# A change to a kernel

A Trainium2 kernel in raw Bass. Each change is traced through the code before it is run; then its result is given, and at the end why.

## The inputs

From the reference program:

~~~python
D_MODEL = 1024
BATCH = 1
SEQ = 512
DEPTH = 1
GRID_W = 64
CTX_LEN = 256
D_A = 1024
HEAD_A = 64
N_HEADS_A = D_A // HEAD_A
DECAY_LORA = 64
ICLR_LORA = 64
GATE_LORA = 128
N_DIR = 2
D_B = 512
POOL_WINDOWS = (2, 4, 8, 16)
POOL_GROUP = D_B // len(POOL_WINDOWS)
N_BRANCH = 2
PEER_HEADS = 8
PEER_NKEYS = 128
PEER_EXPERTS = PEER_NKEYS * PEER_NKEYS
PEER_QDIM = 256
PEER_HALF = PEER_QDIM // 2
PEER_TOPK = 16
PEER_BLOCK = 128
RMS_EPS = 1e-6
GN_EPS = 64e-5
L2_EPS = 1e-12
SHIFT_COLS = 3 * D_A + N_DIR * DECAY_LORA + N_DIR * ICLR_LORA + GATE_LORA
IN_COLS = SHIFT_COLS + D_B + N_BRANCH * D_MODEL
kernel_name = 'hybrid_rwkv7_pool_peer_dit_block'
_drawn_inputs = setup_inputs
def setup_inputs(seed: int = 0) -> dict:
    key = jax.random.key(seed)
    ks = list(jax.random.split(key, 32))
    L, D = DEPTH, D_MODEL
    def nrm(i, shape, scale):
        return jax.random.normal(ks[i], shape, jnp.float32) * scale
    return {
        'x': nrm(0, (BATCH, SEQ, D), 1.0),
        'c': nrm(1, (BATCH, D), 1.0),
        'ctx': nrm(2, (BATCH, CTX_LEN, D), 1.0),
        'c_ctx': nrm(3, (D,), 1.0),
        'w_mod': nrm(4, (L, D, 6 * D), 0.5 * D ** -0.5),
        'b_mod': nrm(5, (L, 6 * D), 0.02),
        'g_pre_mix': 1.0 + nrm(6, (L, D), 0.05),
        'g_post_mix': 1.0 + nrm(7, (L, D), 0.05),
        'g_pre_ffn': 1.0 + nrm(8, (L, D), 0.05),
        'g_post_ffn': 1.0 + nrm(9, (L, D), 0.05),
        'w_in': nrm(10, (L, D, IN_COLS), D ** -0.5),
        'b_gate': nrm(11, (L, N_BRANCH * D), 0.02),
        'mu_shift': jax.random.uniform(ks[12], (L, SHIFT_COLS), jnp.float32),
        'w0': jax.random.uniform(ks[13], (L, N_DIR, D_A), jnp.float32, -6.0, -1.0),
        'w2': nrm(14, (L, N_DIR, DECAY_LORA, D_A), 0.1 * DECAY_LORA ** -0.5),
        'a0': nrm(15, (L, N_DIR, D_A), 0.1),
        'a2': nrm(16, (L, N_DIR, ICLR_LORA, D_A), 0.1 * ICLR_LORA ** -0.5),
        'g2': nrm(17, (L, GATE_LORA, D_A), GATE_LORA ** -0.5),
        'k_k': 0.85 + nrm(18, (L, D_A), 0.05),
        'k_a': 1.0 + nrm(19, (L, D_A), 0.05),
        'r_k': nrm(20, (L, D_A), 0.1),
        'ln_x_w': 1.0 + nrm(21, (L, D_A), 0.05),
        'ln_x_b': nrm(22, (L, D_A), 0.02),
        'w_a_out': nrm(23, (L, D_A, D), D_A ** -0.5),
        'w_pool': nrm(24, (L, len(POOL_WINDOWS), POOL_GROUP, POOL_GROUP), POOL_GROUP ** -0.5),
        'pool_scale': 1.0 + nrm(25, (L, D_B), 0.05),
        'w_b_out': nrm(26, (L, D_B, D), D_B ** -0.5),
        'w_o': nrm(27, (L, D, D), D ** -0.5),
        'peer_wq': nrm(28, (L, D, PEER_HEADS * PEER_QDIM), D ** -0.5),
        'peer_keys': nrm(29, (L, PEER_HEADS, 2, PEER_NKEYS, PEER_HALF), PEER_HALF ** -0.5),
        'peer_u': nrm(30, (L, PEER_EXPERTS, D), D ** -0.5),
        'peer_v': nrm(31, (L, PEER_EXPERTS, D), D ** -0.5),
    }
def setup_inputs(seed=0):
    import zlib
    import numpy as np
    out = dict(_drawn_inputs(seed))
    spreads = {}
    factors = {'g_post_ffn': 3.79, 'b_gate': 3.617, 'w2': 5.135, 'ln_x_b': 3.492}
    for name, (base, spread) in spreads.items():
        noise = np.random.default_rng([zlib.crc32(name.encode()), seed]).standard_normal(out[name].shape)
        drawn = base * np.exp(spread * noise) if base else spread * noise
        out[name] = jnp.asarray(drawn.astype(out[name].dtype))
    for name, factor in factors.items():
        out[name] = (out[name] * factor).astype(out[name].dtype)
    return out
~~~

## The kernel

This version passes the check below. Parts that the changes do not touch are left out, as marked.

~~~python
import itertools
import numpy as np
import concourse.bass as bass
from concourse import mybir
from contextlib import ExitStack
FP32 = mybir.dt.float32
F32R = mybir.dt.float32r
U32 = mybir.dt.uint32
ALU = mybir.AluOpType
ACT = mybir.ActivationFunctionType
AX = mybir.AxisListType
P = 128
# ... lines 13 to 15 left out
T = CTX + SEQ
# ... lines 17 to 20 left out
NDIR = 2
CHUNK = 64
NC = T // CHUNK
CC = CTX // CHUNK
NE = NDIR * NC // 2
# ... lines 26 to 43 left out
RC_K = RC_A + NDIR * T
RC_B = RC_K + NDIR * T
RC_V = RC_B + NDIR * T
RC_EC = RC_V + NDIR * T
RC_BO = RC_EC + NDIR * NC
# ... lines 49 to 67 left out
def build(nc, x, ctx_in, c_in, gvec_in, wmod, wrow_in, wlora_in, wpair_in, pvec_in, lora_in, wz_in, wpool_in,
# ... lines 69 to 81 left out
    with top:
# ... lines 83 to 107 left out
        with ExitStack() as late, ExitStack() as split, ExitStack() as route:
# ... lines 109 to 115 left out
            s_wa, s_g, s_wo, s_x, s_wq = ([sem(late, f"{n}{b}_loaded") for b in range(2)] for n in ("wa", "gate", "wo", "x", "wq"))
# ... lines 117 to 124 left out
def front(nc, sb, sem, g):
# ... lines 126 to 129 left out
    with ExitStack() as st:
# ... lines 131 to 140 left out
        (s_gv, s_xc, s_xx, s_id, s_scz, s_th, s_si, s_sc, s_sel, s_mm, s_mr, s_col, s_mod, s_ssq, s_ms, s_std, s_rs, s_xa, s_xd,
         s_t, s_hfc, s_hfx, s_hi, s_lo, s_ch) = (sem(st, n) for n in (
# ... lines 143 to 151 left out
        with nc.Block() as block:
# ... lines 153 to 177 left out
            def _(act):
# ... lines 179 to 193 left out
                for k in range(KT):
                    act.wait_ge(s_mod, k // 2 + 1)
                    act.wait_ge(s_t, k + 1)
# ... lines 197 to 205 left out
            def _(dve):
# ... lines 207 to 222 left out
                def ready(b):
                    C = slice(2 * b, 2 * b + 2)
# ... lines 225 to 262 left out
            def _(pe):
# ... lines 264 to 281 left out
                def turned(k):
# ... lines 283 to 289 left out
                    tr.then_inc(s_t, 1)
# ... lines 291 to 294 left out
                turned(0)
                turned(1)
                columns(0)
                columns(1)
                for b in range(2, NB):
                    product(b)
                    turned(2 * b - 2)
                    columns(b)
                    turned(2 * b - 1)
                turned(KT - 2)
                turned(KT - 1)
def project(nc, sb, sem, g):
# ... lines 307 to 313 left out
    with ExitStack() as st:
# ... lines 315 to 326 left out
        ex = sb(st, "ex", [P, NDIR, NC, CHUNK + 1])
# ... lines 328 to 333 left out
        cm = sb(st, "cm", [P, NC, CHUNK])
# ... lines 335 to 345 left out
        rr = rec[:, RC_R:RC_A].rearrange("p (d c s) -> p d c s", d=NDIR, c=NC - CC)
        ra = rec[:, RC_A:RC_K].rearrange("p (d c s) -> p d c s", d=NDIR, c=NC)
        kb = rec[:, RC_K:RC_V].rearrange("p (d c w s) -> p d c w s", d=NDIR, c=NC // 2, w=4)
        rk, rb = kb[:, :, :, 0:4:3, :], kb[:, :, :, 1:3, :]
# ... lines 350 to 353 left out
        FIELDS = {"r": (RC_R, RC_A), "a": (RC_A, RC_K), "kb": (RC_K, RC_V), "v": (RC_V, RC_EC),
# ... lines 355 to 358 left out
        (s_pv, s_c, s_vec, s_hi, s_lo, s_z, s_zc, s_sh, s_zs, s_li, s_gi, s_l0, s_lt, s_af, s_ld, s_ex, s_sq, s_n2, s_mx, s_ln, s_rn,
         s_g, s_gc, s_l1, s_at, s_kf, s_vr, s_u, s_kk, s_bk, s_bm, s_bo, s_ec, s_r, s_a, s_k, s_t, s_b, s_ch) = (sem(st, n) for n in (
# ... lines 361 to 384 left out
        with nc.Block() as block:
            @block.sync
            def _(sp):
# ... lines 388 to 417 left out
                for j in range(NPAIR + 1):
# ... lines 419 to 438 left out
                    if j:
                        sp.wait_ge(s_a, 2 * j)
# ... lines 441 to 445 left out
                    if j:
                        sp.wait_ge(s_k, 2 * j)
                        sp.wait_ge(s_b, 2 * j)
                        stored("kb", j - 1)
# ... lines 450 to 457 left out
            def _(pool):
                pool.memset(ex[:, :, :, 0:1], 1.0).then_inc(s_c, 1)
                pool.memset(hc[:, :], -0.5 * DECAY_C).then_inc(s_c, 1)
                pool.memset(cm[:, :, :], 1.0).then_inc(s_c, 1)
                pool.wait_ge(s_c, 3)
                pool.memset(cm[:, :, 0:1], 0.0).then_inc(s_c, 1)
            @block.scalar
            def _(act):
# ... lines 466 to 520 left out
                def turned(j):
# ... lines 522 to 533 left out
                H, L = slice(64, P), slice(0, 64)
# ... lines 535 to 542 left out
                act.wait_ge(s_c, 4)
                for j in range(NPAIR):
# ... lines 545 to 562 left out
                    turned(j)
# ... lines 564 to 567 left out
            def _(dve):
# ... lines 569 to 588 left out
                def parts(d):
                    return ((slice(0, NC), lambda a: chunks(a)),) if d == 0 else tuple(
                        (slice(a // CHUNK, (a + m) // CHUNK), lambda t, a=a, m=m: chunks(t[:, a:a + m])[:, ::-1, ::-1]) for a, m in SEG)
# ... lines 592 to 602 left out
                def unit(j):
                    dve.wait_ge(s_rn, j + 1)
                    if j:
                        dve.wait_ge(s_t, 3 * j)
                    dve.scalar_tensor_tensor(uk[:, :], zs[:, j % 2, 1, :], col(j, KK), rn[:, :], ALU.mult, ALU.mult).then_inc(s_u, 1)
                def keys(j):
                    k = zs[:, j % 2, 1, :]
                    for d in range(NDIR):
                        dve.wait_ge(s_kf, 2 * j + d + 1)
                        for C, view in parts(d):
                            o = chunks(kf[:, d, :])[:, C, :]
                            dve.tensor_tensor(o, o, view(k), ALU.mult).then_inc(s_kk, 1)
                    dve.wait_ge(s_kk, 3 * j + 3)
                    if j:
                        dve.wait_ge(s_bm, j)
                    ch(dve.tensor_tensor(tb[:, :], kf[:, 0, CTX:T], kf[:, 1, CTX:T][:, ::-1], ALU.add))
                    dve.scalar_tensor_tensor(tb[:, :], tb[:, :], col(j, HRK), zs[:, j % 2, 0, CTX:T], ALU.mult, ALU.mult).then_inc(s_bk, 1)
                def queries(j):
# ... lines 621 to 623 left out
                    for d in range(NDIR):
                        dve.wait_ge(s_ex, 4 * j + 2 * d + 1)
                        dve.tensor_tensor(rr[:, d, :, :], r[:, ::-1, ::-1] if d else r, ex[:, d, CC:NC, 1:CHUNK + 1],
                                          ALU.mult).then_inc(s_r, 1)
                def keys_out(j):
                    if j:
                        dve.wait_ge(s_st["kb"], 16 * j)
# ... lines 631 to 639 left out
                def removal(j):
# ... lines 641 to 643 left out
                    for d in range(NDIR):
                        for i, (C, view) in enumerate(parts(d)):
                            ins = dve.scalar_tensor_tensor(ra[:, d, C, :], view(uk), -1.0, ex[:, d, C, 0:CHUNK], ALU.mult, ALU.mult)
                            ins.then_inc(s_a, 1) if i + 1 == len(parts(d)) else ch(ins)
                def addition(j):
                    for d in range(NDIR):
                        for C, view in parts(d):
                            o = chunks(al[:, j % 2, d, :])[:, C, :]
                            dve.scalar_tensor_tensor(o, o, 1.0, view(uk), ALU.add, ALU.mult).then_inc(s_t, 1)
                    if j:
                        dve.wait_ge(s_st["kb"], 16 * j)
                    for d in range(NDIR):
                        dve.wait_ge(s_t, 3 * j + 1 + 2 * d)
# ... lines 657 to 681 left out
                for dst, src, m, o in ((HMU, slice(PV_MU, PV_MU + 3), 0.5, 0.0), (OMU, slice(PV_MU, PV_MU + 3), -1.0, 1.0),
                                       (HW, slice(PV_W0, PV_W0 + 4), 0.5, 0.0), (HKA, slice(PV_KA, PV_KA + 1), 0.5, 0.0),
                                       (OKA, slice(PV_KA, PV_KA + 1), -0.5, 1.0), (HRK, slice(PV_RK, PV_RK + 1), 0.5, 0.0)):
# ... lines 685 to 691 left out
                dve.wait_ge(s_c, 4)
# ... lines 693 to 697 left out
                for j in range(NPAIR + 1):
# ... lines 699 to 702 left out
                    if j:
                        unit(j - 1)
                        keys(j - 1)
# ... lines 706 to 726 left out
            def _(pe):
# ... lines 728 to 736 left out
                def lora(j, i, done):
                    for d in range(NDIR):
                        R = slice(64 * d, 64 * d + 64)
# ... lines 740 to 776 left out
def pools(nc, sb, sem, g):
# ... lines 778 to 782 left out
    with ExitStack() as st:
# ... lines 784 to 807 left out
        with nc.Block() as block:
# ... lines 809 to 874 left out
            def _(dve):
# ... lines 876 to 884 left out
                def pooled(i):
# ... lines 886 to 889 left out
                    R, C = slice(PAD, PAD + ROWS), slice(PAD, PAD + GRID_W)
# ... lines 891 to 964 left out
def invert(nc, sb, sem, g):
# ... lines 966 to 973 left out
    with ExitStack() as st:
# ... lines 975 to 981 left out
        ab = xb[:, :, :].rearrange("p u t -> p (u t)").rearrange("p (r i d c s) -> p r i d c s", r=2, i=2, d=NDIR, c=NC)
# ... lines 983 to 997 left out
        (s_c, s_t, s_tc, s_ri, s_ric, s_inv, s_rx, s_rxc, s_rt, s_rtc, s_y, s_yc, s_z, s_zc, s_xs, s_ch, s_gy) = (
# ... lines 999 to 1005 left out
        quarter = lambda p, b: slice(64 * p + HB * b, 64 * p + HB * b + HB)
        PARTS = ((0, 0, 8, 0), (1, 0, 8, 1), (2, 8, 4, 0), (6, 8, 4, 1))
        with nc.Block() as block:
            @block.gpsimd
            def _(pool):
                made = 0
                def done(ins):
                    nonlocal made
                    made += 1
                    ins.then_inc(s_c, 1)
                    pool.wait_ge(s_c, made)
# ... lines 1017 to 1025 left out
            def _(sp):
                def pair(j):
                    if j >= 2:
                        sp.wait_ge(s_t, 4 * (j - 1))
                    sp.dma_start(ab[:, j % 2, 0, :, :, :], record[j, :, RC_A:RC_K].rearrange(
                        "p (d c s) -> p d c s", d=NDIR, c=NC)).then_inc(s_ab[j % 2], 16)
# ... lines 1032 to 1081 left out
            def _(act):
# ... lines 1083 to 1107 left out
                def products(b, i):
                    j = NG * b + i
                    for r, (c, e0, n, h) in enumerate(PARTS):
                        act.wait_ge(s_t, 4 * j + r + 1)
                        act.activation(ts[:, b, i, e0:e0 + n, h, :], bank[c][:, 0:n * CHUNK].rearrange(
                            "p (e t) -> p e t", e=n), ACT.Copy).then_inc(s_tc, 1)
# ... lines 1114 to 1142 left out
                act.wait_ge(s_c, 8)
# ... lines 1144 to 1181 left out
            def _(dve):
# ... lines 1183 to 1195 left out
                dve.wait_ge(s_c, 8)
# ... lines 1197 to 1223 left out
            def _(pe):
# ... lines 1225 to 1234 left out
                def products(b, i):
                    j = NG * b + i
                    pe.wait_ge(s_ab[j % 2], 32 * (j // 2) + 32)
                    for r in (0, 2):
                        (c0, e0, n, _), (c1, _, _, _) = PARTS[r:r + 2]
                        if j:
                            pe.wait_ge(s_tc, 4 * (j - 1) + r + 2)
                        for x in range(n):
                            cp, d = divmod(e0 + x, 2)
                            for p in range(2):
                                for h, c in enumerate((c0, c1)):
                                    R = slice(64 * h, 64 * h + 64)
# ... lines 1247 to 1249 left out
                                    if x == n - 1 and p == 1:
                                        mm.then_inc(s_t, 1)
                def turned_in(b, n):
                    if n == 0:
                        pe.wait_ge(s_tc, 4 * NG * b + 4 * NG)
# ... lines 1255 to 1259 left out
                def turned_out(b):
                    pe.wait_ge(s_inv, b + 1)
                    pe.wait_ge(s_tc, 4 * NPAIR)
# ... lines 1263 to 1279 left out
                        mm.then_inc(s_rt, 1)
                def inner(b, r):
                    if r == 0:
                        pe.wait_ge(s_rxc, 16 * b + 16)
                        pe.wait_ge(s_rtc, 8 * b + 8)
                    tu = flat(ts[:, b, :, :, :, :])
                    if r >= 3:
                        pe.wait_ge(s_yc, 12 * b + 2 * (r - 2))
                    for u in range(16):
                        for p in range(2):
                            mm = pe.matmul(bank[r % 3][quarter(p, 1), HB * u:HB * u + HB], tu[quarter(p, 0), 16 * r + u, HB:CHUNK],
                                           xy[quarter(p, 0), 16 * r + u, :], start=True, stop=True)
                    mm.then_inc(s_y, 1)
                def corner(b, r):
                    if r == 0:
                        pe.wait_ge(s_ric, 32)
                    pe.wait_ge(s_yc, 12 * b + 2 * (r + 1))
                    if r >= 3:
                        pe.wait_ge(s_zc, 12 * b + 2 * (r - 2))
                    for u in range(16):
                        for p in range(2):
                            mm = pe.matmul(bank[4 + r % 3][quarter(p, 0), HB * u:HB * u + HB], xy[quarter(p, 1), 16 * r + u, :],
                                           xb[quarter(p, 1), 16 * r + u, HB:CHUNK], start=True, stop=True)
                    mm.then_inc(s_z, 1)
                for i in range(NG):
                    products(0, i)
                    gate(i)
                for n in range(16):
                    turned_in(0, n)
                for i in range(NG):
                    products(1, i)
                    gate(4 + 2 * i)
                    gate(5 + 2 * i)
                for n in range(16):
                    turned_in(1, n)
                    if n % 4 == 3:
                        gate(12 + n // 4)
                gate(16)
                turned_out(0)
                gate(17)
                gate(18)
                for r in range(6):
                    inner(0, r)
                    if r % 2:
                        gate(19 + r // 2)
                for r in range(6):
                    corner(0, r)
                    if r % 2:
                        gate(22 + r // 2)
                for m in range(25, NZ):
                    gate(m)
                turned_out(1)
                for r in range(6):
                    inner(1, r)
                for r in range(6):
                    corner(1, r)
def scan(nc, sb, sem, g):
    ident, bank, o_hi, o_lo, record, x_dram = (g[k] for k in ("ident", "bank", "o_hi", "o_lo", "record", "x_dram"))
    XC = NC - CC
    NL = NE * XC // NC
    NS = NC - 2
    with ExitStack() as st:
        kb = sb(st, "lkb", [P, NDIR, NC // 2, 4, CHUNK])
        var = sb(st, "lvar", [P, 4, NDIR, NC, CHUNK])
        lv, la = var[:, 0, :, :, :], var[:, 1, :, :, :]
        lr = (var[:, 2, :, CC:NC, :], var[:, 3, :, CC:NC, :])
        dkb = var[:, 0:2, :, :, :].rearrange("p q d c s -> p (q d c s)").rearrange("p (d c w s) -> p d c w s", d=NDIR, c=NC // 2, w=4)
        ec = sb(st, "ec", [P, 2, NDIR, NC])
        bg = sb(st, "bg", [P, 2, SEQ])
        pv = sb(st, "pv2", [P, PV_N])
        xs = sb(st, "xs", [P, NE, 2, CHUNK])
        ka = sb(st, "ka", [P, NE, 2, CHUNK])
        kr = sb(st, "kbt_rkb", [P, NE, 2, 2, 2, CHUNK])
        vp = sb(st, "vt_pw", [P, NE, 2, 2, CHUNK])
        ra = sb(st, "rhs_a", [P, NE, 2, 2, CHUNK])
        pa = sb(st, "pw_a", [P, NE, 2, CHUNK])
        nn, mt, hs = (sb(st, n, [P, NC, NDIR, HEAD]) for n in ("nn", "mtr", "hst"))
        gg = sb(st, "gg", [P, 2, NL // 2, NDIR, CHUNK])
        y = sb(st, "y", [P, 2 * XC // 2, HEAD])
        of = sb(st, "of", [P, SEQ])
# ... lines 1360 to 1370 stand in the diff
             "y_turned", "y_taken", "readout_ready", "o_hi_made", "o_lo_made", "dve_chain_c"))
        s_lr, s_le = (s_lr0, s_lr1), (s_le0, s_le1)
        HALF = (slice(0, 64), slice(64, P))
# ... lines 1374 to 1379 stand in the diff
            @block.sync
            def _(sp):
# ... lines 1382 to 1389 stand in the diff
                sp.dma_start(xs[:, :, :, :], x_dram[0].rearrange("p (e h t) -> p e h t", e=NE, h=2)).then_inc(s_x, 16)
                for j in range(1, NPAIR + 1):
                    if j < NPAIR:
                        if j:
                            sp.wait_ge(s_t, 12 * j)
                        sp.dma_start(lv, field(j, RC_V)).then_inc(s_lv, 16)
                        if j >= 2:
                            sp.wait_ge(s_d, j - 1)
                        sp.dma_start(ec[:, j % 2, :, :], record[j, :, RC_EC:RC_BO].rearrange("p (d c) -> p d c", d=NDIR)).then_inc(s_le[j % 2], 16)
                        if j:
# ... lines 1400 to 1406 stand in the diff
                        if j >= 2:
                            sp.wait_ge(s_gc, 8 * (j - 1))
                        sp.dma_start(lr[j % 2], queries(j)).then_inc(s_lr[j % 2], 16)
                        if j:
                            sp.wait_ge(s_pw, 6 * j)
                        sp.dma_start(xs[:, :, :, :], x_dram[j].rearrange("p (e h t) -> p e h t", e=NE, h=2)).then_inc(s_x, 16)
                    if j:
                        if j >= 2:
                            sp.wait_ge(s_o, j - 1)
                        sp.dma_start(bg[:, :, :], record[j - 1, :, RC_BO:].rearrange("p (q t) -> p q t", q=2)).then_inc(s_bg, 16)
                        sp.dma_start(pv[:, :], g["pvec_in"][j - 1]).then_inc(s_bg, 16)
                    if j == 1:
                        for b in range(2):
                            sp.dma_start(g["wraw"][:, b, :, :], g["wa_in"][b].rearrange("p (k n) -> p k n", k=KT)).then_inc(g["s_wa"][b], 16)
                            sp.dma_start(g["wor"][:, b, :], g["wo_in"][b]).then_inc(g["s_wo"][b], 16)
                            sp.dma_start(g["gr"][:, b, 0, :], g["ga_dram"][b]).then_inc(g["s_g"][b], 16)
                            sp.dma_start(g["gr"][:, b, 1, :], g["gb_dram"][b]).then_inc(g["s_g"][b], 16)
                            sp.dma_start(g["xt"][:, b, :], g["x"][0, b * P:(b + 1) * P, :]).then_inc(g["s_x"][b], 16)
                sp.wait_ge(s_ol, NPAIR)
                for b in range(2):
                    sp.wait_ge(g["s_wa"][b], 16)
                    sp.wait_ge(g["s_wo"][b], 16)
                    sp.wait_ge(g["s_g"][b], 32)
                    sp.wait_ge(g["s_x"][b], 16)
            @block.gpsimd
            def _(pool):
                made = 0
                def done(ins):
                    nonlocal made
                    made += 1
                    ins.then_inc(s_c, 1)
                    pool.wait_ge(s_c, made)
                for m in (mge, mgt, mgr):
                    done(pool.memset(m[:, :], 1.0))
                for R in HALF:
                    done(pool.affine_select(out=mge[R, :], in_=mge[R, :], compare_op=ALU.is_ge, fill=0.0, base=0,
                                            pattern=[[1, CHUNK]], channel_multiplier=-1))
                    done(pool.affine_select(out=mgt[R, :], in_=mgt[R, :], compare_op=ALU.is_gt, fill=0.0, base=0,
                                            pattern=[[1, CHUNK]], channel_multiplier=-1))
                    done(pool.affine_select(out=mgr[R, :], in_=mgr[R, :], compare_op=ALU.is_ge, fill=0.0, base=CHUNK - 1,
                                            pattern=[[-1, CHUNK]], channel_multiplier=-1))
                done(pool.tensor_tensor(i2[:, :], ident[:, 0:64], ident[:, 64:P], ALU.add))
                for j in range(NPAIR):
# ... lines 1450 to 1455 stand in the diff
                            pool.wait_ge(s_a, 2 * NR * j + 2 * NR)
                        else:
                            pool.wait_ge(s_t, 12 * j + 3)
                        wide = e[:, d, :].rearrange("p (c w) -> p c w", w=2).unsqueeze(3).broadcast_to((P, NC // 2, 2, CHUNK))
                        for w in (slice(0, 4, 3), slice(1, 3)):
                            pool.tensor_tensor(dkb[:, d, :, w, :], kb[:, d, :, w, :], wide, ALU.mult).then_inc((s_kp, s_bp)[d], 1)
                    if j:
                        pool.wait_ge(s_h, NS * j)
                    pool.tensor_tensor(mt[:, :, :, :], i2[:, :].unsqueeze(1).unsqueeze(1).broadcast_to((P, NC, NDIR, HEAD)),
                                       e.rearrange("p d c -> p c d").unsqueeze(3).broadcast_to((P, NC, NDIR, HEAD)),
                                       ALU.mult).then_inc(s_d, 1)
            @block.scalar
            def _(act):
                def turn(j, n):
                    act.wait_ge(s_t, 12 * j + n + 1)
                    src = bank[2 + n % 3][:, :].rearrange("p (e h k) -> p e h k", e=4, h=2)
                    if n < 3:
                        for p in range(2):
                            act.activation(vp[HALF[p], 4 * n:4 * n + 4, p, :, :], src[HALF[p], :, :, :], ACT.Copy).then_inc(s_tc, 1)
                    elif n < 6:
                        act.activation(ra[:, 4 * (n - 3):4 * (n - 3) + 4, :, 1, :], src, ACT.Copy).then_inc(s_tc, 1)
                    else:
                        d, m = divmod(n - 6, 3)
                        src = bank[2 + n % 3][:, :].rearrange("p (e c h k) -> p e c h k", e=2, c=2, h=2)
                        for i in range(2):
                            act.activation(kr[:, 4 * m + 2 * i + d, :, :, 0, :], src[:, i, :, :, :], ACT.Copy).then_inc(s_tc, 1)
                def front(j):
                    for n in range(6):
                        turn(j, n)
                    values(j, 0)
                    values(j, 1)
                    for n in range(6, 12):
                        turn(j, n)
                def values(j, r):
                    act.wait_ge(s_kv, 3 * j + r + 1)
                    act.activation(ra[:, 4 * r:4 * r + 4, :, 0, :], bank[r % 2][:, :].rearrange(
                        "p (e h v) -> p e h v", e=4, h=2), ACT.Copy).then_inc(s_kvc, 1)
                def updates(j):
                    for r, (c0, n) in enumerate(((0, 4), (4, 2))):
                        for p in range(2):
                            act.wait_ge(s_n, 4 * j + 2 * r + p + 1)
                            act.activation(nn[:, 2 * c0 + p:2 * (c0 + n):2, :, :], bank[p][:, 0:n * 2 * HEAD].rearrange(
                                "p (c d v) -> p c d v", c=n, d=2), ACT.Copy).then_inc(s_nc, 1)
                def weighted(j, r):
                    act.wait_ge(s_pw, 6 * j + r + 1)
                    src = bank[2 + r % 3][:, :].rearrange("p (e h q k) -> p e h q k", e=2, h=2, q=2)
                    for p in range(2):
                        act.activation(vp[HALF[1 - p], 2 * r:2 * r + 2, p, :, :], src[HALF[1 - p], :, :, 0, :], ACT.Copy).then_inc(s_pwc, 1)
                    if r < 2:
                        act.activation(pa[:, 2 * r:2 * r + 2, :, :], src[:, :, :, 1, :], ACT.Copy).then_inc(s_pa0, 1)
                def taken(j):
                    act.wait_ge(s_y, j + 1)
                    act.activation(y[:, :, :].rearrange("p a v -> p (a v)"), bank[6][:, :], ACT.Copy).then_inc(s_yc, 1)
                def squared(j):
                    act.wait_ge(s_cen, j + 1)
                    act.activation(ysq[:, :, :], y[:, :, :], ACT.Square).then_inc(s_sq, 1)
                def rooted(j):
                    act.wait_ge(s_var, j + 1)
                    act.activation(ym[:, 1, :], ym[:, 1, :], ACT.Sqrt).then_inc(s_std, 1)
                def raised(j):
                    act.wait_ge(s_o, j + 1)
                    act.activation(o_hi[:, j, :], of[:, :], ACT.Copy).then_inc(s_oh, 1)
                front(0)
                for j in range(NPAIR):
                    if j:
                        taken(j - 1)
                    weighted(j, 0)
                    weighted(j, 1)
                    values(j, 2)
                    weighted(j, 2)
                    weighted(j, 3)
                    if j:
                        squared(j - 1)
                    weighted(j, 4)
                    weighted(j, 5)
                    if j:
                        rooted(j - 1)
                    updates(j)
                    if j:
                        raised(j - 1)
# ... lines 1536 to 1542 left out
            def _(dve):
                ch = Chain(dve, s_ch)
                dve.wait_ge(s_c, 10)
                def masked(j, n):
                    for h in range(2):
                        dve.wait_ge(s_a, 8 * j + 2 * n + h + 1)
                        if n % 2 == 0:
                            e0, m = (0, 8) if n == 0 else (8, 4)
                            dve.tensor_tensor(ka[:, e0:e0 + m, h, :], bank[h][:, 0:m * CHUNK].rearrange("p (e t) -> p e t", e=m),
                                              mgt[:, :].unsqueeze(1).broadcast_to((P, m, CHUNK)), ALU.mult).then_inc(s_am, 1)
# ... lines 1553 to 1555 left out
                        for d in range(NDIR):
                            b = src[:, d, :, :, :]
                            dve.tensor_tensor(kr[:, e0 + d:e0 + 4:2, :, h, 1, :], b[:, :, :, ::-1] if d else b,
                                              (mge, mgr)[d][:, :].unsqueeze(1).unsqueeze(1).broadcast_to((P, 2, 2, CHUNK)),
                                              ALU.mult).then_inc(s_am, 1)
                def middle(j):
                    dve.wait_ge(s_d, j + 1)
                    for p in range(2):
                        dve.wait_ge(s_m, 6 * j + p + 1)
                        o = mt[:, p:CC:2, :, :]
                        dve.tensor_tensor(o, bank[(2, 5)[p]][:, 0:HEAD * CC].rearrange("q (c d v) -> q c d v", c=CC // 2, d=2), o,
                                          ALU.add).then_inc(s_mc, 1)
                    for r in range(2):
                        c0 = CC + 4 * r
                        for p in range(2):
                            dve.wait_ge(s_m, 6 * j + 2 * r + p + 3)
                            src = bank[MG[r][p]][:, :].rearrange("p (c d w) -> p c d w", c=2, d=2)
                            o = mt[:, c0 + p:c0 + 4:2, :, :]
                            dve.tensor_tensor(o, src[:, :, :, 0:HEAD], o, ALU.add).then_inc(s_mc, 1)
                            for d in range(NDIR):
                                own = lr[j % 2][:, d, 4 * r + p:4 * r + 4:2, :]
                                dve.tensor_tensor(gg[:, p, 2 * r:2 * r + 2, d, :], src[:, :, d, HEAD:], own[:, :, ::-1] if d else own,
                                                  ALU.add).then_inc(s_gc, 1)
                def step(j, c):
                    dve.wait_ge(s_h, NS * j + c)
                    dve.tensor_tensor(hs[:, c + 1, :, :], bank[5][:, 128 * (c % 2):128 * (c % 2) + 128].rearrange(
                        "p (d v) -> p d v", d=2), nn[:, c, :, :], ALU.add).then_inc(s_hs, 1)
                def weights(j, r):
                    if j < NPAIR:
                        dve.wait_ge(s_pwc, 12 * j + 2 * r + 2)
                        dve.tensor_copy(pa[:, 2 * r:2 * r + 2, :, :], bank[2 + r % 3][:, :].rearrange(
                            "p (e h q k) -> p e h q k", e=2, h=2, q=2)[:, :, :, 1, :]).then_inc(s_pa1, 1)
                def readout(j):
                    dve.wait_ge(s_yc, j + 1)
                    dve.tensor_tensor(y[:, :, :].rearrange("p a v -> p (a v)"), y[:, :, :].rearrange("p a v -> p (a v)"),
                                      bank[7][:, :], ALU.add).then_inc(s_ys, 1)
                    dve.wait_ge(s_ys, j + 1)
                    ch(dve.tensor_reduce(ym[:, 0, :], y[:, :, :], AX.X, ALU.add))
                    ch(dve.tensor_scalar(ym[:, 0, :], ym[:, 0, :], 1.0 / HEAD, None, ALU.mult))
                    wide = lambda i: ym[:, i, :].unsqueeze(2).broadcast_to((P, XC, HEAD))
                    ch(dve.tensor_tensor(y[:, :, :], y[:, :, :], wide(0), ALU.subtract))
                    dve.sem_inc(s_cen, 1)
                    weights(j + 1, 2)
                    weights(j + 1, 3)
                    dve.wait_ge(s_sq, j + 1)
                    ch(dve.tensor_reduce(ym[:, 1, :], ysq[:, :, :], AX.X, ALU.add))
                    ch(dve.tensor_scalar(ym[:, 1, :], ym[:, 1, :], 1.0 / HEAD, GN_EPS, ALU.mult, ALU.add))
                    dve.sem_inc(s_var, 1)
                    weights(j + 1, 4)
                    weights(j + 1, 5)
                    dve.wait_ge(s_std, j + 1)
                    ch(dve.reciprocal(ym[:, 2, :], ym[:, 1, :]))
                    dve.tensor_tensor(y[:, :, :], y[:, :, :], wide(2), ALU.mult).then_inc(s_yn, 1)
                def gated(j):
                    dve.wait_ge(s_yt, j + 1)
                    dve.wait_ge(s_bg, 32 * j + 32)
                    dve.scalar_tensor_tensor(ysq[:, :, :].rearrange("p a v -> p (a v)"), bank[4][:, :], pv[:, PV_LNW:PV_LNW + 1],
                                             bg[:, 0, :], ALU.mult, ALU.add).then_inc(s_yo, 1)
                    dve.wait_ge(s_yo, j + 1)
                    if j:
                        dve.wait_ge(s_oh, j)
                    dve.scalar_tensor_tensor(of[:, :], ysq[:, :, :].rearrange("p a v -> p (a v)"), pv[:, PV_LNB:PV_LNB + 1],
                                             bg[:, 1, :], ALU.add, ALU.mult).then_inc(s_o, 1)
                def lowered(j):
                    dve.wait_ge(s_oh, j + 1)
                    dve.tensor_tensor(o_lo[:, j, :], of[:, :], o_hi[:, j, :].bitcast(FP32), ALU.subtract).then_inc(s_ol, 1)
                for n in range(NR):
                    masked(0, n)
                for r in range(2, 6):
                    weights(0, r)
                for j in range(NPAIR):
                    middle(j)
                    for c in range(1, NC - 1):
                        step(j, c)
                        if j and c == 1:
                            gated(j - 1)
                        if j < NPAIR - 1 and c <= NR:
                            masked(j + 1, c - 1)
                        if j and c == 5:
                            lowered(j - 1)
                    readout(j)
                gated(NPAIR - 1)
                lowered(NPAIR - 1)
            @block.tensor
            def _(pe):
                pe.wait_ge(s_c, 10)
                def products(j, n):
                    if n == 0:
                        pe.wait_ge(s_lk, 16 * j + 16)
                        pe.wait_ge(s_la, 16 * j + 16)
                        if j:
# ... lines 1647 to 1652 stand in the diff
                            cp, d = divmod(e0 + x, 2)
                            for p in range(2):
                                for h in range(2):
                                    mm = pe.matmul(bank[h][HALF[p], CHUNK * x:CHUNK * x + CHUNK], kb[HALF[h], d, cp, 3 * p, :],
                                                   la[HALF[h], d, 2 * cp + p, :], start=True, stop=True)
                                    if x == m - 1 and p == 1:
                                        mm.then_inc(s_a, 1)
                        return
                    if n == 1:
                        pe.wait_ge(s_lr[j % 2], 16 * (j // 2) + 16)
                    for x in range(4):
                        cp, d = divmod(NE - NL + 4 * (n // 2) + x, 2)
                        for p in range(2):
                            o = CHUNK * (2 * x + p)
                            for q in range(2):
                                for h in range(2):
                                    mm = pe.matmul(bank[h][HALF[q], o:o + CHUNK], kb[HALF[h], d, cp, 2 * p + q, :],
                                                   lr[j % 2][HALF[h], d, 2 * cp + p - CC, :], start=True, stop=True)
                                    if x == 3 and p == 1 and q == 1:
                                        mm.then_inc(s_a, 1)
                def turn(j, n):
                    if n == 0:
                        pe.wait_ge(s_lv, 16 * j + 16)
                    if n == 3:
                        pe.wait_ge(s_la, 16 * j + 16)
                    if n == 6:
                        pe.wait_ge(s_kp, 2 * j + 2)
                    if n == 9:
                        pe.wait_ge(s_bp, 2 * j + 2)
                    if n >= 3:
                        pe.wait_ge(s_tc, TC[-1] * j + TC[n - 2])
                    elif j:
                        pe.wait_ge(s_mc, 6 * j)
                        pe.wait_ge(s_gc, 8 * j)
                        pe.wait_ge(s_pwc, 12 * j)
                        pe.wait_ge(s_pa1, 4 * j)
                        if n == 2 and j >= 2:
                            pe.wait_ge(s_yo, j - 1)
                    for x in range(4):
                        if n < 6:
                            cp, d = divmod(4 * (n % 3) + x, 2)
                            src = (lv, la)[n // 3][:, d, 2 * cp:2 * cp + 2, :].rearrange("p c s -> p (c s)")
                        else:
                            (d, m), (i, p) = divmod(n - 6, 3), divmod(x, 2)
                            src = dkb[:, d, 2 * m + i, 2 * p:2 * p + 2, :].rearrange("p q s -> p (q s)")
                        mm = pe.transpose(bank[2 + n % 3][:, P * x:P * x + P], src, ident[:, :])
                    mm.then_inc(s_t, 1)
                def own(j, r):
                    if r < 2:
                        pe.wait_ge(s_am, NA * j + NA)
                        pe.wait_ge(s_tc, TC[-1] * j + TC[3])
                    else:
                        pe.wait_ge(s_kvc, 3 * j + 1)
                    for x in range(4):
                        for h in range(2):
                            for p in range(2):
                                o = CHUNK * (2 * x + h)
                                mm = pe.matmul(bank[r % 2][HALF[p], o:o + CHUNK], ka[HALF[p], 4 * r + x, h, :],
                                               vp[HALF[p], 4 * r + x, p, h, :], start=True, stop=True)
                    mm.then_inc(s_kv, 1)
                def weighted(j, r):
                    pe.wait_ge(s_kvc, 3 * j + r // 2 + 1)
                    if r == 0:
                        pe.wait_ge(s_x, 16 * j + 16)
                    if r >= 3:
                        pe.wait_ge(s_pwc, 12 * j + 2 * (r - 2))
                        if r < 5:
                            pe.wait_ge(s_pa0, 2 * j + r - 2)
                        else:
                            pe.wait_ge(s_pa1, 4 * j + 1)
                    else:
                        pe.wait_ge(s_tc, TC[-1] * j + TC[-1])
                    for x in range(2):
                        for h in range(2):
                            for p in range(2):
                                o = P * (2 * x + h)
                                mm = pe.matmul(bank[2 + r % 3][HALF[1 - p], o:o + P], xs[HALF[p], 2 * r + x, h, :],
                                               ra[HALF[p], 2 * r + x, h, :, :].rearrange("p q k -> p (q k)"), start=True, stop=True)
                    mm.then_inc(s_pw, 1)
                def updates(j, r):
# ... lines 1733 to 1818 left out
                def turned(j):
# ... lines 1820 to 1838 left out
                for j in range(NPAIR):
# ... lines 1840 to 1850 left out
                    if j:
                        turned(j - 1)
                    for c in range(1, NC - 1):
# ... lines 1854 to 1868 left out
                for i in range(NC - 2, 2 * (NPAIR - 1)):
                    ahead(i)
                turned(NPAIR - 1)
def mix(nc, st, sb, sem, g):
# ... lines 1873 to 1875 left out
    s_wa, s_g, s_wo, s_x, s_wq, s_keys = (g[k] for k in ("s_wa", "s_g", "s_wo", "s_x", "s_wq", "s_keys"))
# ... lines 1877 to 1888 left out
    (s_bc, s_wah, s_wal, s_ya, s_ga, s_m, s_mh, s_ml, s_woh, s_wol, s_mix, s_sq, s_v, s_std, s_hx, s_x2, s_h2, s_xs0, s_xs1, s_hs0, s_hs1,
     s_t, s_hh, s_hl, s_ch) = (sem(st, n) for n in (
# ... lines 1891 to 1898 left out
    with nc.Block() as block:
        @block.sync
        def _(sp):
# ... lines 1902 to 1921 left out
            for t in range(TT):
# ... lines 1923 to 1926 left out
                if t + 2 < TT:
                    sp.wait_ge(s_xs[t % 2], 16 * (t // 2) + 16)
                    sp.dma_start(xt[:, t % 2, :], g["x"][0, (t + 2) * P:(t + 3) * P, :]).then_inc(s_x[t % 2], 16)
# ... lines 1930 to 1937 left out
        def _(act):
# ... lines 1939 to 1949 left out
            def turned(t):
                for b in range(2):
                    act.wait_ge(s_t, 2 * t + b + 1)
# ... lines 1953 to 1965 left out
            for t in range(TT):
# ... lines 1967 to 1981 left out
                if t:
                    turned(t - 1)
# ... lines 1984 to 1988 left out
            turned(TT - 1)
        @block.vector
        def _(dve):
# ... lines 1992 to 2012 left out
            def turned(t):
# ... lines 2014 to 2030 left out
            for t in range(TT):
# ... lines 2032 to 2037 left out
                if t >= 2:
                    dve.wait_ge(s_hs[t % 2], 16 * (t // 2))
                    dve.wait_ge(s_t, 2 * t - 2)
# ... lines 2041 to 2044 left out
                dve.wait_ge(s_x[t % 2], 16 * (t // 2) + 16)
                dve.tensor_tensor(xt[:, t % 2, :], xt[:, t % 2, :], hn[:, t % 2, :], ALU.add).then_inc(s_x2, 1)
                if t:
                    turned(t - 1)
# ... lines 2049 to 2058 left out
            turned(TT - 1)
        @block.tensor
        def _(pe):
# ... lines 2062 to 2079 left out
            def turned(t):
                pe.wait_ge(s_h2, t + 1)
                for b in range(2):
# ... lines 2083 to 2087 left out
                    mm.then_inc(s_t, 1)
# ... lines 2089 to 2102 left out
            for t in range(TT):
                for n in range(2):
                    if t >= 2:
                        pe.wait_ge(s_hx, 2 * (t - 2) + n + 1)
                    C = slice(512 * n, 512 * n + 512)
# ... lines 2108 to 2113 left out
                if t:
                    turned(t - 1)
            turned(TT - 1)
# ... lines 2117 to 2173 left out
def peer(nc, st, sb, sem, g):
# ... lines 2175 to 2206 left out
    (s_hi, s_lo, s_q, s_qc, s_s, s_sc, s_la, s_st, s_bt, s_ic, s_x, s_e, s_ch, s_ud, s_ge, s_gc, s_dg, s_vd, s_hc0, s_hc1,
# ... lines 2208 to 2231 left out
    with nc.Block() as block:
# ... lines 2233 to 2245 left out
        def _(sp):
# ... lines 2247 to 2255 left out
            for h in range(HEADS):
                if h + 2 < HEADS:
                    weights(h + 2)
                sp.wait_ge(s_la, h + 1)
# ... lines 2260 to 2274 left out
        def _(act):
# ... lines 2276 to 2287 left out
            def score(h):
# ... lines 2289 to 2297 left out
                act.activation(later[:, 1:3, :].rearrange("p t n -> p (t n)"), bank[5][:, :], ACT.Copy).then_inc(s_la, 1)
            def exp(s):
                act.wait_ge(s_x, s + 1)
# ... lines 2301 to 2351 left out
        def _(dve):
# ... lines 2353 to 2369 left out
            def numbers(s):
# ... lines 2371 to 2373 left out
                rt.shifted(dve, ch, s).then_inc(s_x, 1)
# ... lines 2375 to 2399 left out
            def result(t):
# ... lines 2401 to 2404 left out
                for n in range(2):
                    C = slice(512 * n, 512 * n + 512)
# ... lines 2407 to 2452 left out
        def _(pe):
# ... lines 2454 to 2463 left out
            def score(h):
# ... lines 2465 to 2467 left out
                if h:
                    pe.wait_ge(s_sc, 2 * h)
                    pe.wait_ge(s_la, h)
# ... lines 2471 to 2554 left out
~~~

## The check

Each version is built for the chip and then run in the instruction-level simulator with its race detector on. The run must end, and the outputs must be finite and agree with the reference within bounds. A version can fail by a data race, a semaphore race, a deadlock, NaN or inf, wrong values, a read of memory that it has not written, or a refusal by the build. The simulator fills memory that was never written with NaN and refuses most reads of bytes that still belong to an earlier tile. The race detector takes semaphore waits and drains, with what follows from them, as order. Queue order serves between TensorE's matmuls and transposes, except in the row-tile case below; on another engine it does not order a compute instruction's write after an earlier compute instruction's read, whatever the distance. It also counts as data races, when nothing orders them, two engines on one PSUM bank and 32-partition quadrant, reads included; two matmuls from different row tiles of one tiling mode into one bank and quadrant; and two Pool instructions in which different Q7 cores both read or both write the same 16 partitions, the cores being counted from each operand's start partition. A wait on an engine's compute instruction covers its earlier compute instructions. Most reads of SBUF or PSUM bytes last written under another tensor's name are refused, padding included.

## Change 1, to the kernel above

~~~diff
--- before.py
+++ after.py
@@ -1360,11 +1360,11 @@
         ysq = sb(st, "ysq", [P, 2 * XC // 2, HEAD])
         ym = sb(st, "ym", [P, 3, XC])
         mge, mgt, mgr, i2 = (sb(st, n, [P, CHUNK]) for n in ("mge", "mgt", "mgr", "i2"))
-        (s_c, s_lv, s_la, s_lk, s_lr0, s_lr1, s_le0, s_le1, s_x, s_bg, s_a, s_am, s_t, s_tc, s_kp, s_bp, s_d,
+        (s_c, s_lv, s_la, s_lk, s_lr0, s_lr1, s_le0, s_le1, s_x, s_bg, s_l2, s_a, s_am, s_t, s_tc, s_kp, s_bp, s_d,
          s_kv, s_kvc, s_pw, s_pwc, s_pa0, s_pa1, s_n, s_nc, s_m, s_mc, s_gc, s_h, s_hs, s_y, s_yc, s_ys, s_cen, s_sq, s_var,
          s_std, s_yn, s_yt, s_yo, s_o, s_oh, s_ol, s_ch) = (sem(st, n) for n in (
              "consts_c", "v_loaded", "a_loaded", "kb_loaded", "r0_loaded", "r1_loaded", "ec0_loaded",
-             "ec1_loaded", "x_loaded_c", "bonus_gate_loaded", "a_product", "a_masked", "turned", "turned_copied",
+             "ec1_loaded", "x_loaded_c", "bonus_gate_loaded", "kb_rest_loaded", "a_product", "a_masked", "turned", "turned_copied",
              "kb_decayed0", "kb_decayed1", "diagonal_set", "akv_product", "akv_copied", "pw_product", "w_copied", "pa_copied_act", "pa_copied_dve",
              "n_product", "n_copied", "m_product", "m_ready", "g_ready", "h_product", "state_ready",
              "y_product", "y_copied", "y_summed", "centred", "squared", "var_ready", "std_ready", "normalised",
@@ -1374,6 +1374,7 @@
         TC = (0, 2, 4, 6, 7, 8, 9, 11, 13, 15, 17, 19, 21)
         MG = ((3, 4), (2, 3))
         NR = 4
+        CP = ((slice(0, 4), s_lk), (slice(4, NC // 2), s_l2))
         NA = 12
         state = lambda c: nn[:, 0, :, :] if c == 1 else hs[:, c, :, :]
         with nc.Block() as block:
@@ -1382,8 +1383,9 @@
                 field = lambda j, o: record[j, :, o:o + NDIR * T].rearrange("p (d c s) -> p d c s", d=NDIR, c=NC)
                 keys = lambda j: record[j, :, RC_K:RC_V].rearrange("p (d c w s) -> p d c w s", d=NDIR, c=NC // 2, w=4)
                 queries = lambda j: record[j, :, RC_R:RC_A].rearrange("p (d c s) -> p d c s", d=NDIR, c=XC)
-                sp.dma_start(kb[:, :, :, :, :], keys(0)).then_inc(s_lk, 16)
                 sp.dma_start(la, field(0, RC_A)).then_inc(s_la, 16)
+                for c, s in CP:
+                    sp.dma_start(kb[:, :, c, :, :], keys(0)[:, :, c, :, :]).then_inc(s, 16)
                 sp.dma_start(lv, field(0, RC_V)).then_inc(s_lv, 16)
                 sp.dma_start(lr[0], queries(0)).then_inc(s_lr[0], 16)
                 sp.dma_start(ec[:, 0, :, :], record[0, :, RC_EC:RC_BO].rearrange("p (d c) -> p d c", d=NDIR)).then_inc(s_le[0], 16)
@@ -1400,7 +1402,8 @@
                             sp.wait_ge(s_a, 2 * NR * j)
                             sp.wait_ge(s_kp, 2 * j)
                             sp.wait_ge(s_bp, 2 * j)
-                        sp.dma_start(kb[:, :, :, :, :], keys(j)).then_inc(s_lk, 16)
+                        for c, s in CP:
+                            sp.dma_start(kb[:, :, c, :, :], keys(j)[:, :, c, :, :]).then_inc(s, 16)
                         if j:
                             sp.wait_ge(s_t, 12 * j)
                         sp.dma_start(la, field(j, RC_A)).then_inc(s_la, 16)
@@ -1450,6 +1453,7 @@
                     e = ec[:, j % 2, :, :]
                     pool.wait_ge(s_le[j % 2], 16 * (j // 2) + 16)
                     pool.wait_ge(s_lk, 16 * j + 16)
+                    pool.wait_ge(s_l2, 16 * j + 16)
                     for d in range(NDIR):
                         if d:
                             pool.wait_ge(s_t, 12 * j + 6)
@@ -1647,6 +1651,8 @@
                             pe.wait_ge(s_nc, 4 * j)
                     else:
                         pe.wait_ge(s_am, NA * j + (2, 6, 8)[n - 1])
+                        if n == 1:
+                            pe.wait_ge(s_l2, 16 * j + 16)
                     if n % 2 == 0:
                         e0, m = (0, 8) if n == 0 else (8, 4)
                         for x in range(m):
~~~

### Trace

1. Hunks in order.
 - Names: `s_l2` is added after `s_bg`, and `"kb_rest_loaded"` after `"bonus_gate_loaded"`.
 - Constants: `CP` pairs kb column slice 0:4 with `s_lk`, and 4:NC//2 with `s_l2`.
 - Sync, start: the `la` load moves ahead of `kb`, and the `kb` load becomes two DMAs, one per `CP` entry.
 - Sync, loop: the `kb` refill becomes the same two DMAs, behind the same three waits.
 - Pool: a wait for `s_l2` at 16j + 16 is added after the `s_lk` wait.
 - TensorE `products`: a wait for `s_l2` at 16j + 16 is added at n = 1.

2. Sizes. T = 256 + 512 = 768, CHUNK = 64, NC = 12, CC = 4, NC//2 = 6, NE = 2·12//2 = 12, XC = 8, NL = 12·8//12 = 8. `kb` is [P, 2, 6, 4, 64]. The slices 0:4 and 4:6 cover the six columns once, with no gap and no overlap.

3. Do the tuple and the name list still match in length and position? The targets number 18 on the first line (`s_c` to `s_d`), 19 on the second and 8 on the third, so 45. The names number 7, then 8 (`ec1_loaded` to `turned_copied`), then 9 (to `pa_copied_dve`), 7, 8 and 6, which is also 45. `s_bg` is tenth in both, `s_l2` is eleventh against `"kb_rest_loaded"`, and `s_a` is twelfth against `"a_product"`. The unpacking holds. One more semaphore brings scan to 45 of its own. The chip has 256 per core, and the `project` block opens 39 in its printed tuple alone, so nothing suggests exhaustion.

4. Are the two DMA operands legal and equal in shape? In SBUF, `kb[:, :, 0:4, :, :]` is 128 partitions, a d step of 1536 elements and a run of 1024. The DRAM side `keys(0)[:, :, 0:4, :, :]` is [128, 2, 4, 4, 64] with the same inner run. The second pair is [128, 2, 2, 4, 64] on both sides, a run of 512. The partitions stay in dim 0 and the last dim is contiguous. There are five written dims, as in the load that was replaced, and w and s still merge with c. Each engine gets a handful of descriptors, far below 65,535. Dtypes are untouched.

5. Which columns does each product read? `products(j, 0)` has e0 = 0, m = 8, so cp = 0 to 3 through `kb[HALF[h], d, cp, 3 * p, :]`. It waits for `s_lk` and `s_la`. Column 3 is the last read, and the `s_lk` DMA writes 0:4. The boundary fits exactly, for d = 0 and d = 1 alike, because each DMA covers both directions.

6. While the second DMA is still in flight, can its writes touch the bytes n = 0 reads? For d = 0 it writes elements 1024 to 1535, and for d = 1 elements 2560 to 3071. The reads of n = 0 lie in 0 to 1023 and 1536 to 2559. They are disjoint bytes, so leaving these two unordered is harmless.

7. n = 1: cp = (12 − 8 + 0 + x)//2 gives 2, 2, 3, 3, all in the first part. The new wait stands here anyway: `pe.wait_ge(s_l2, 16 * j + 16)`. n = 2: e0 = 8, m = 4, cp = 4 and 5, in the second part. n = 3: cp = (4 + 4 + x)//2, also 4 and 5. Neither n = 2 nor n = 3 waits for `s_l2` itself. Is n = 1 always issued first? The call sites for TensorE are partly left out, but DVE's `masked(j, n)` waits for `s_a` at 8j + 2n + h + 1 and reads n-dependent shapes from the same two banks, while n = 2 waits for `s_am` at 12j + 6. That count includes the four masks of n = 1 (2 after n = 0, then 6), and those need `s_a` at 8j + 3 and 8j + 4. Hence n = 1 stands before n = 2 and the wait has been passed. For j = 0 the value is 16, for j = 3 it is 64, for the last pair 16·NPAIR.

8. Pool reads all six columns in `pool.tensor_tensor(dkb[:, d, :, w, :], kb[:, d, :, w, :], wide, ALU.mult)`. Before either direction it waits for `s_lk` and now `s_l2`, each at 16j + 16. Both parts of pair j have landed. A load of one part with the other stale is excluded, since each semaphore has one DMA per pair.

9. Can a refill overwrite a part still being read? Before both DMAs for j stand `s_a` ≥ 2·NR·j = 8j, `s_kp` ≥ 2j and `s_bp` ≥ 2j. Each product round gives two `s_a` increments, four rounds give 8 per pair, so at j = 1 all of pair 0's kb matmuls are done. Pool gives two `s_kp` and two `s_bp` per pair, so its reads of pair 0 are done as well. Both parts stand after all three waits; there is no path that issues the second without them. At j = NPAIR − 1 the same counts apply.

10. Could two DMAs in flight share `s_l2` and meet one wait? The Trainium skill (DMA: Bandwidth & Descriptors) warns of this when increments of two DMAs overlap, since each comes as up to sixteen separate ones. The pair-j DMA is issued after `s_bp` ≥ 2j, and Pool's increments for pair j − 1 follow its wait for `s_l2` ≥ 16j. So the previous 16 had all arrived. TensorE's wait at n = 1 of pair j − 1 is also ahead of that DMA, through `s_a` ≥ 8j. The same reasoning serves `s_lk`, whose waits at n = 0 and in Pool are unchanged. No wait can be satisfied by a foreign increment.

11. Does the new wait close a cycle? Sync issues the second part straight after the first with nothing between. TensorE at n = 0 already needed the first part, so by n = 1 the second is issued or about to be. Pool's added wait likewise depends only on a DMA whose gate equals that of `s_lk`. The refill for j needs Pool and TensorE to have finished j − 1, and those need only the loads of j − 1. No edge points back.

12. The start order: `la` goes first, then both kb parts, then `lv`. At pair 0 no wait counts across those semaphores: `s_la`, `s_lk`, `s_l2` and `s_lv` are each waited for separately. Could the earlier `la` load clash with `dkb`, which lies on the same bytes of `var`? Pool's write of d = 1 waits for `s_t` ≥ 6 and `s_a` ≥ 8, which follow the `la` reads. The d = 0 half lies on `lv` and waits for `s_t` ≥ 3. The move changes nothing there.

13. Other readers of `kb`: the printed `turn` reads `lv`, `la` and `dkb`, while `own` and `weighted` read `ka`, `vp`, `xs` and `ra`. The body of `updates` and later TensorE helpers are left out, and no verdict is drawn from them. Every printed consumer of the masked products waits for `s_am` at NA·j + NA, which lies past n = 3 and so past the second load.

14. Python names: `for c, s in CP` binds locals inside `_(sp)`; `field`, `keys` and `queries` use only their arguments and globals, and the rearrange letters are strings. The last increment of `s_l2` is waited for by Pool and TensorE, so no load is left open at the block's end.

15. Weighing: no fault came out of the printed lines. The riskiest new access is the read of kb columns 4 and 5 at n = 2, which carries no wait of its own; it is closed by `pe.wait_ge(s_l2, 16 * j + 16)` at n = 1, kept ahead of it by the `s_am` count. The refill side is closed by the three waits above both DMAs. The forecast is that the version passes, with a small remainder for the left-out lines.

Verdict before the run: it passes the check (chance of passing: 95 in 100).

### Result

The version passed the check.

## Why change 1 passed

A near version failed with a semaphore race:

~~~text
SemaphoreRace: PE (I-8459) waits for semaphore $114 kb_loaded >= 16, which can be met by SP (I-6815) (incremented it to 16) and also by SP (I-6816) (incremented it to 32): on hardware the wait may pass after either.
~~~

From that version to this one (the hunks that bear on the fault; 3 others are left out):

~~~diff
--- before.py
+++ after.py
@@ -1375,5 +1375,5 @@
         MG = ((3, 4), (2, 3))
         NR = 4
-        CP = (slice(0, 4), slice(4, NC // 2))
+        CP = ((slice(0, 4), s_lk), (slice(4, NC // 2), s_l2))
         NA = 12
         state = lambda c: nn[:, 0, :, :] if c == 1 else hs[:, c, :, :]
@@ -1385,6 +1385,6 @@
                 queries = lambda j: record[j, :, RC_R:RC_A].rearrange("p (d c s) -> p d c s", d=NDIR, c=XC)
                 sp.dma_start(la, field(0, RC_A)).then_inc(s_la, 16)
-                for c in CP:
-                    sp.dma_start(kb[:, :, c, :, :], keys(0)[:, :, c, :, :]).then_inc(s_lk, 16)
+                for c, s in CP:
+                    sp.dma_start(kb[:, :, c, :, :], keys(0)[:, :, c, :, :]).then_inc(s, 16)
                 sp.dma_start(lv, field(0, RC_V)).then_inc(s_lv, 16)
                 sp.dma_start(lr[0], queries(0)).then_inc(s_lr[0], 16)
@@ -1645,5 +1646,5 @@
                 def products(j, n):
                     if n == 0:
-                        pe.wait_ge(s_lk, 32 * j + 32 if j else 16)
+                        pe.wait_ge(s_lk, 16 * j + 16)
                         pe.wait_ge(s_la, 16 * j + 16)
                         if j:
@@ -1651,6 +1652,6 @@
                     else:
                         pe.wait_ge(s_am, NA * j + (2, 6, 8)[n - 1])
-                        if j == 0 and n == 1:
-                            pe.wait_ge(s_lk, 32)
+                        if n == 1:
+                            pe.wait_ge(s_l2, 16 * j + 16)
                     if n % 2 == 0:
                         e0, m = (0, 8) if n == 0 else (8, 4)
~~~

The risky point is the start of TensorE's first product round. `products(0, 0)` reads kb columns 0 to 3 while the DMA of columns 4 and 5 may still be in flight.

In the near version both first loads ran `.then_inc(s_lk, 16)`, and TensorE waited with `pe.wait_ge(s_lk, 32 * j + 32 if j else 16)`. The message reports PE I-8459 waiting for kb_loaded >= 16, which SP I-6815 or I-6816 can meet. The counts 16 and 32 are the first two increments of `s_lk`, which are the halves of `keys(0)`. The deciding rule is in the message: different increments can meet one wait. The DMA skill page gives the ground on the chip. Each DMA's completion arrives as separate +1s, so a sum of 16 can mix both DMAs while the first half is unfinished.

Here `CP = ((slice(0, 4), s_lk), (slice(4, NC // 2), s_l2))` gives each half its own semaphore. `pe.wait_ge(s_lk, 16 * j + 16)` can then be met only by the first half.

TensorE first reads columns 4 and 5 at n = 2, and Pool reads them behind its own `s_l2` wait. TensorE's reads are covered by `pe.wait_ge(s_l2, 16 * j + 16)` at n = 1, which precedes them because n = 2 needs `s_am` at 12j + 6, the masks of n = 1 included. Refills wait for `s_a`, `s_kp` and `s_bp` of the pair before, so each semaphore has one DMA in flight.

The trace in hindsight. The forecast was right. Step 8 (one DMA per semaphore and pair) and step 10 decided it, with steps 5 to 7 for the columns.

Step 11 is false in "those need only the loads of j − 1": `products` also waits for `s_am` and `s_nc`, and Pool for `s_t` and, before `mt`, `s_h`. The run ended, which settles the deadlock doubt.

Step 13 is false in "Every printed consumer of the masked products waits": `own(j, 2)` waits only for `s_kvc` at 3j + 1, which follows `own(j, 0)` and with it that round's `s_am` wait.

Step 14 is false in "use only their arguments and globals": the lambdas also use `record`, and `queries` uses `XC`, both locals of `scan`; closures make this harmless.

Step 7 inferred the TensorE call order without the left-out call sites. The pass settles, in the simulator, the doubt of step 13 about left-out readers.

To carry over. When one load is split into two DMAs and a consumer waits for the first part alone, check that the parts increment different semaphores, or that the later part's increment is ordered after that wait or after the first part's increments, and, as here, that the first reader of the later part on each engine follows a wait for its own full count.
